# A change to a kernel

A Trainium2 kernel in raw Bass. Each change is traced through the code before it is run; then its result is given, and at the end why.

## The inputs

From the reference program:

~~~python
D_MODEL = 1024
BATCH = 1
SEQ = 256
DEPTH = 2
GRID_W = 64
CTX_LEN = 256
D_MIX = D_MODEL
GROUP_W = D_MIX // 4
GLA_HEADS = 4
GLA_DV = GROUP_W // GLA_HEADS
GLA_DK = GLA_DV // 2
GLA_QK_W = GLA_HEADS * GLA_DK
GLA_GATE_RANK = 16
GLA_GATE_NORM = 16.0
GLA_CHUNK = 64
CONF_WIDTH = 31
SC_WIDTH = 3
POOL_WINDOWS = (2, 4, 8, 16)
POOL_GROUPS = 4
POOL_GW = GROUP_W // POOL_GROUPS
N_GROUPS = 4
EXPERTS_PER_GROUP = 8
N_EXPERTS = N_GROUPS * EXPERTS_PER_GROUP
TOP_K_INNER = 2
D_EXPERT = D_MODEL // 2
MOE_BLOCK = 256
NORM_EPS = 1e-6
IN_SPLITS = (GLA_QK_W, GLA_QK_W, GROUP_W, GROUP_W, GLA_GATE_RANK, GLA_GATE_RANK,
             2 * GROUP_W, GROUP_W, GROUP_W, GROUP_W, GROUP_W)
N_IN = 2 * GLA_QK_W + 2 * GLA_GATE_RANK + 8 * GROUP_W
kernel_name = 'hybrid_parallel_group_flow_block'
_drawn_inputs = setup_inputs
def setup_inputs(seed: int = 0) -> dict:
    key = jax.random.key(seed)
    keys = iter(jax.random.split(key, 32))
    def rnd(shape, scale):
        return jax.random.normal(next(keys), shape, jnp.float32) * scale
    L, D = DEPTH, D_MODEL
    return {
        'x': rnd((BATCH, SEQ, D), 1.0),
        'c': rnd((BATCH, D), 1.0),
        'ctx': rnd((BATCH, CTX_LEN, D), 1.0),
        'c_ctx': rnd((D,), 1.0),
        'w_mod': rnd((L, D, 6 * D), 0.5 * D ** -0.5),
        'b_mod': rnd((L, 6 * D), 0.02),
        'g_norm1': 1.0 + rnd((L, D), 0.05),
        'g_norm2': 1.0 + rnd((L, D), 0.05),
        'w_in': rnd((L, D, N_IN), D ** -0.5),
        'gla_w_gate_f': rnd((L, GLA_GATE_RANK, GLA_QK_W), GLA_GATE_RANK ** -0.5),
        'gla_b_gate_f': rnd((L, GLA_QK_W), 0.1),
        'gla_w_gate_b': rnd((L, GLA_GATE_RANK, GLA_QK_W), GLA_GATE_RANK ** -0.5),
        'gla_b_gate_b': rnd((L, GLA_QK_W), 0.1),
        'gla_g_out': 1.0 + rnd((L, GROUP_W), 0.05),
        'conf_w_dw': rnd((L, CONF_WIDTH, GROUP_W), CONF_WIDTH ** -0.5),
        'conf_b_dw': rnd((L, GROUP_W), 0.02),
        'conf_ln_g': 1.0 + rnd((L, GROUP_W), 0.05),
        'conf_ln_b': rnd((L, GROUP_W), 0.02),
        'sc_w_dw': rnd((L, SC_WIDTH, GROUP_W), SC_WIDTH ** -0.5),
        'pool_w': rnd((L, POOL_GROUPS, POOL_GW, POOL_GW), POOL_GW ** -0.5),
        'pool_scale': 1.0 + rnd((L, GROUP_W), 0.1),
        'w_out': rnd((L, D_MIX, D), D_MIX ** -0.5),
        'router_w_group': rnd((L, D, N_GROUPS), D ** -0.5),
        'router_b_group': rnd((L, N_GROUPS), 0.01),
        'router_w_expert': rnd((L, D, N_EXPERTS), D ** -0.5),
        'router_b_expert': rnd((L, N_EXPERTS), 0.01),
        'expert_w_in': rnd((L, N_EXPERTS, D, 2 * D_EXPERT), D ** -0.5),
        'expert_w_out': rnd((L, N_EXPERTS, D_EXPERT, D), D_EXPERT ** -0.5),
        'g_final': 1.0 + rnd((D,), 0.05),
    }
def setup_inputs(seed=0):
    import zlib
    import numpy as np
    out = dict(_drawn_inputs(seed))
    spreads = {}
    factors = {'c_ctx': 2.983,
     'gla_w_gate_f': 2.752,
     'gla_b_gate_f': 5.475,
     'gla_w_gate_b': 3.403,
     'gla_b_gate_b': 8.0,
     'gla_g_out': 5.184,
     'conf_b_dw': 5.134,
     'conf_ln_g': 5.796,
     'conf_ln_b': 21.34,
     'router_b_group': 14.404,
     'router_b_expert': 21.91,
     'pool_scale': 3.177}
    for name, (base, spread) in spreads.items():
        noise = np.random.default_rng([zlib.crc32(name.encode()), seed]).standard_normal(out[name].shape)
        drawn = base * np.exp(spread * noise) if base else spread * noise
        out[name] = jnp.asarray(drawn.astype(out[name].dtype))
    for name, factor in factors.items():
        out[name] = (out[name] * factor).astype(out[name].dtype)
    return out
~~~

## The kernel

This version passes the check below. Parts that the changes do not touch are left out, as marked.

~~~python
import numpy as np
from contextlib import ExitStack
import concourse.bass as bass
from concourse import mybir
ALU = mybir.AluOpType
ACT = mybir.ActivationFunctionType
F32 = mybir.dt.float32
BF16 = mybir.dt.bfloat16
I32 = mybir.dt.int32
U32 = mybir.dt.uint32
AX_X = mybir.AxisListType.X
P = 128
D = 1024
KT = D // P
DEPTH = 2
SEQ = 256
CTX = 256
XT_TILES = SEQ // P
TILES = (SEQ + CTX) // P
GRID_W = 64
ROWS = SEQ // GRID_W
# ... lines 22 to 27 left out
GATE_NORM = 16.0
# ... lines 29 to 34 left out
NG = 4
EPG = 8
NE = NG * EPG
# ... lines 38 to 45 left out
V_CB, V_LG, V_LB, V_SC, V_PS = CONF_K, CONF_K + 1, CONF_K + 2, CONF_K + 3, CONF_K + 3 + SC_K
# ... lines 47 to 50 left out
PADW = 8
PX = GRID_W + 2 * PADW
POOL_X = ROWS * PX
# ... lines 54 to 58 left out
    at = 0
# ... lines 60 to 66 left out
CONST_N = _const_layout()
# ... lines 68 to 110 left out
def gla_steps(l):
    nt = layer_tiles(l)
    last = nt - 1
    steps = [("scores", 0), ("scores", 1), ("pre", 0, 0), ("pre", 0, 1), ("o", 0), ("mod", 10), ("mod", 11)]
    for t in range(1, nt):
        if t + 1 < nt:
            steps.append(("scores", t + 1))
        steps.append(("o", t))
        if t == 1:
            steps.append(("modT", 5))
# ... lines 121 to 134 stand in the diff
    for name, *args in gla_steps(l):
        if name == "scores":
# ... lines 137 to 142 stand in the diff
            jobs.append(((name, *args), readers[name]))
    return jobs
def psum_jobs(l, opened=False):
    nt = layer_tiles(l)
    jobs = []
    norms = [(("norm", 0, k), "AD"[k % 2]) for k in range(KT)]
# ... lines 149 to 155 stand in the diff
    jobs += [(("vec",), "D")]
# ... lines 157 to 166 left out
    jobs += [(("mod", 8), "A"), (("mod", 9), "A")]
# ... lines 168 to 180 stand in the diff
class PsumJobs:
    def __init__(self, jobs):
        self.keys = [k for k, _ in jobs]
        self.readers = [c for _, c in jobs]
        self.at = {k: i for i, k in enumerate(self.keys)}
# ... lines 186 to 192 left out
        self.last = {}
        self.where = {}
        self.next = 0
    def lay_out(self, order):
        held = {b: -1 for b in range(8)}
        for key in order:
# ... lines 199 to 205 left out
        self.where = {}
    def add(self, key, slot):
        self.count[slot] += 16
        self.where[key] = (slot, self.count[slot])
def stream(l):
    keys = [(l, "win", n) for n in (0, 1, 2, 4, 3)] + [(l, "mod", 4), (l, "mod", 5)]
    if l == 0:
        keys = [(0, "mod", 0)] + keys[0:1] + [(0, "mod", n) for n in (1, 2, 3)] + keys[1:]
    keys += [(l, "wout", 0)] * (l == 0) + [(l, "mod", 6), (l, "mod", 7)] + [(l, "wout", 0)] * (l > 0)
    keys += [(l, "mod", 8), (l, "mod", 9), (l, "wout", 1), (l, "mod", 10), (l, "mod", 11)]
    if l + 1 < DEPTH:
        keys += [(l + 1, "mod", n) for n in range(4)]
    return keys
# ... lines 219 to 225 left out
def build(nc, t_in, out):
    ctx = ExitStack()
    with ctx:
        def sb(name, shape, dt=F32):
            return ctx.enter_context(nc.sbuf_tensor(name, shape, dt))
        def sem(name):
            return ctx.enter_context(nc.semaphore(name))
        SLOT = 4 * D
        ring = sb("ring", [P, 6 * SLOT])
        X = sb("resid", [P, TILES, D])
# ... lines 236 to 241 left out
        cst = sb("cst", [P, CONST_N])
# ... lines 243 to 249 left out
        wrt = sb("wrt", [P, KT, NE + NG])
# ... lines 251 to 254 left out
        modv = sb("modv", [P, 2, 2, 2, KT])
# ... lines 256 to 267 left out
        banks = ctx.enter_context(nc.psum_tensor("bank", [P, 8, 512], F32))
        PS = [banks[:, i, :] for i in range(8)]
        hd = nc.dram_tensor("h_rows", [4 * TILES * P, QTR], F32, kind="Internal").ap()
        gd = nc.dram_tensor("gate_rows", [2 * 2 * DEPTH, D], F32, kind="Internal").ap()
        def const(name, parts=P):
            a, n = CONST_COLS[name]
            return cst[0:parts, a:a + n]
# ... lines 275 to 277 left out
        def bc(ap, axis, n):
            v = ap.unsqueeze(axis)
            shape = list(v.shape)
            shape[axis] = n
            return v.broadcast_to(shape)
        ident = const("ident")
        ones = const("ones")
        slot = [ring[:, s * SLOT:(s + 1) * SLOT] for s in range(6)] + [states[:, :], work[:, 6144 - SLOT:], actT[:, :]]
        aT = actT[:, :].rearrange("p (k t) -> p k t", k=KT)
        bg_rows = actT[0:3 * KT * DEPTH, 0:P]
        xn = work[:, 0:4096].rearrange("p (t d) -> p t d", t=TILES)
# ... lines 289 to 299 left out
        S = states[:, :].rearrange("p (i c n) -> p i c n", i=2, c=NCH)
# ... lines 301 to 303 left out
        htok = states[:, 0:4096].rearrange("p (t d) -> p t d", t=TILES)
# ... lines 305 to 320 left out
        sm = Small()
        ss = sm(TILES)
        rstd = sm(TILES)
        sso = sm(TILES * HEADS)
        ro = sm(TILES * HEADS)
# ... lines 326 to 332 stand in the diff
        pos = sm(2 * TILES).rearrange("p (j t) -> p j t", j=2)
        cnt = sm(17)
# ... lines 335 to 341 left out
        lgT = work[:, 3072:3584]
# ... lines 343 to 347 left out
        made, read_a, read_d = sem("made"), sem("read_a"), sem("read_d")
        slot_ready = [sem(f"slot_ready{s}") for s in range(9)]
        s_c = sem("conditions_loaded")
        s_cst = sem("constants_loaded")
# ... lines 352 to 365 left out
        s_modv = sem("modulation_ready")
        s_gvec = sem("gate_columns_ready")
        s_ss = sem("squares_summed")
        s_rstd = sem("rstd_ready")
        s_so, s_ro = sem("o_squares_summed"), sem("o_rstd")
        s_xn = sem("normed")
# ... lines 372 to 379 left out
        s_qbd = sem("q_by_heads")
# ... lines 381 to 386 stand in the diff
        s_M = sem("choices_ready")
# ... lines 388 to 396 left out
        b_idx, b_xs, b_t1, b_xeT, b_hid, b_raw, b_t2, b_sil, b_hT, b_out, b_ye, b_sel, b_scA, b_scB, b_evA, b_evB = [
            [sem(f"b_{n}{l}") for l in range(DEPTH)] for n in b_names]
# ... lines 399 to 407 left out
        jobs = PsumJobs([j for l in range(DEPTH) for j in psum_jobs(l)])
        jobs.lay_out([k for l in range(DEPTH) for k, _ in psum_jobs(l, opened=True)])
        chunks = Ring()
# ... lines 411 to 417 left out
        LAYER_T = [layer_tiles(l) for l in range(DEPTH)]
        def take(eng, l, *key):
            i = jobs.at[(l,) + key]
            eng.wait_ge(made, i + 1)
            return PS[jobs.where[(l,) + key]]
        def done(ins, who, l, *key):
            i = jobs.at[(l,) + key]
            jobs.taken[who].append(i)
            assert jobs.taken[who] == sorted(jobs.taken[who]) and jobs.upto[i][who] == len(jobs.taken[who]), key
            return ins.then_inc(read_a if who == "A" else read_d, 1)
        def got(eng, who, l, *key):
            eng.wait_ge(read_a if who == "A" else read_d, jobs.upto[jobs.at[(l,) + key]][who])
# ... lines 430 to 436 left out
        def norm_base(l, n):
            return sum(TILES + LAYER_T[i] for i in range(l)) + TILES * n
        wmod = [t_in["w_mod"][l].rearrange("(p k) n -> p k n", k=KT) for l in range(DEPTH)]
        win = [t_in["w_in"][l].rearrange("(k p) n -> p k n", k=KT) for l in range(DEPTH)]
        wout = [t_in["w_out"][l].rearrange("(k p) n -> p k n", p=P) for l in range(DEPTH)]
# ... lines 442 to 457 left out
        def route(dve, link, tt, ts, stt, quarter, first_tokens, l, nt):
            N = nt * P
# ... lines 460 to 470 stand in the diff
            link(red(gm, lg, ALU.max))
# ... lines 472 to 475 left out
            link(red(cm, c4, ALU.max))
# ... lines 477 to 484 stand in the diff
                link(stt(t2, t1, 0.0, rev32, ALU.is_ge, ALU.mult))
# ... lines 486 to 518 left out
                done(dve.tensor_copy(xtab[0:1, 3 * PLACES:3 * PLACES + 1], bank[0:1, 2 * NE:2 * NE + 1]), "D", l, "blocks")
# ... lines 520 to 522 left out
                done(dve.tensor_copy(ahead_of[0:NE, :], bank[0:NE, 0:2]), "D", l, "blocks")
# ... lines 524 to 544 left out
            for j in range(2):
# ... lines 546 to 554 stand in the diff
            if not more:
                bank = take(dve, l, "lists")
                done(dve.tensor_copy(xrow[0:1, 0:3 * PLACES + 2], bank[0:1, 0:3 * PLACES + 2]), "D", l, "lists")
# ... lines 558 to 574 left out
            ts(gtab[:, 0:MAX_BLOCKS], f0, const("qrow"), None, ALU.add).then_inc(s_tab, 1)
# ... lines 576 to 581 stand in the diff
# ... lines 582 to 590 left out
        def load_modulation(eng, l):
            b = t_in["b_mod"][l].rearrange("(i p k) -> p i k", p=P, k=KT)
            eng.dma_start(bmod[:, :, :], b).then_inc(s_mpar, 16)
            eng.dma_start(gnorm[:, :], t_in["g_norm2"][l].rearrange("(p k) -> p k", k=KT)).then_inc(s_mpar, 16)
# ... lines 595 to 624 left out
        def _(sp):
# ... lines 626 to 629 left out
            for l in range(DEPTH):
# ... lines 631 to 665 left out
                def expert_chunk(e, c, s):
# ... lines 667 to 672 left out
                    sp.dma_start(dst, src).then_inc(slot_ready[s], 16)
                if l + 1 < DEPTH:
                    ahead = (0, 1), (0, 0), (0, 2), (2, 1), (1, 0), (2, 0), (2, 2), (1, 1), (1, 2)
                else:
# ... lines 677 to 709 stand in the diff
                with sp.Fori(1, NE // 3 if l + 1 < DEPTH else turns_in_all(sp)) as turn:
# ... lines 711 to 715 left out
            for t in range(XT_TILES):
                sp.wait_ge(s_fin, t + 1)
                sp.dma_start(out[0, t * P:(t + 1) * P, :], X[:, t, :]).then_inc(s_out, 16)
            sp.wait_ge(s_out, 16 * XT_TILES)
# ... lines 720 to 722 left out
            def link(ins):
                steps[0] += 1
                ins.then_inc(s_pool, 1)
                pool.wait_ge(s_pool, steps[0])
# ... lines 727 to 846 left out
        def _(act):
            steps = [0]
            def link(ins):
                steps[0] += 1
                ins.then_inc(s_act, 1)
                act.wait_ge(s_act, steps[0])
            def copy(o, i, func=ACT.Copy, **kw):
                return act.activation(o, i, func, **kw)
            act.dma_start(cst[:, 0:INV], t_in["consts"][:, 0:INV]).then_inc(s_cst, 16)
# ... lines 856 to 862 left out
# ... lines 863 to 868 stand in the diff
                rows = msb[:, :].rearrange("p (k q) -> p k q", k=KT)[:, :, 64 * (n % 2):64 * (n % 2 + 1)]
                done(copy(rows, bank[:, :].rearrange("p (q k) -> p k q", k=KT)), "A", l, "mod", n)
            def quarter_rows(l, q, name):
                half = slice(512 * (q % 2), 512 * (q % 2 + 1))
                done(copy(msb[:, half], take(act, l, name, q)), "A", l, name, q)
            def root_of_squares(l, n, t):
                if n == 1:
                    act.wait_ge(s_res, sum(LAYER_T[:l]) + t + 1)
                elif l and t < LAYER_T[l - 1]:
                    act.wait_ge(s_comb, 2 * l - 1 + (t // 2 if LAYER_T[l - 1] == TILES else t))
                    act.wait_ge(s_gend, l)
# ... lines 880 to 902 stand in the diff
                vs = 2 if l < DEPTH - 1 else 1
# ... lines 904 to 915 stand in the diff
                            part = aT[:, 2 * q, 256 * v:256 * v + 256]
                            ins = copy(part, part, ACT.Identity, bias=modv[:, 0, 0, v, 2 * q:2 * q + 1],
                                       scale=modv[:, 0, 1, v, 2 * q:2 * q + 1])
# ... lines 919 to 925 stand in the diff
# ... lines 926 to 991 left out
                def squares(t):
                    bank = take(act, l, "o", t)
                    sq = ex[:, t % 2, 0:2, :].rearrange("p t c -> p (t c)")
                    if t >= 2:
                        act.wait_ge(s_y, sum(LAYER_T[:l]) + t - 1)
                    done(copy(sq, bank[:, 0:256], ACT.Square), "A", l, "o", t)
                    act.wait_ge(s_so, n_y + t + 1)
# ... lines 999 to 1015 stand in the diff
                    for h in range(2):
                        bank = take(act, l, "htok", t, h)
                        done(copy(htok[:, t, 512 * h:512 * (h + 1)], bank[:, :]), "A", l, "htok", t, h)
# ... lines 1019 to 1026 stand in the diff
                copy(rr[3][:, 0:nt], rr[2][:, 0:nt], ACT.Exp).then_inc(s_eg, 1)
# ... lines 1028 to 1030 left out
                for b in range(2):
                    bank = take(act, l, "first", b)
                    copy(xg[:, b, :], bank[:, 0:QTR]).then_inc(s_xg, 1)
# ... lines 1034 to 1036 left out
                with act.Fori(0, count) as k:
                    act.wait_ge(b_hid[l], k + 1)
                    copy(raw, PS[1][:, 0:256]).then_inc(b_raw[l], 1)
                    act.wait_ge(b_t2[l], k + 1)
# ... lines 1041 to 1047 stand in the diff
            tr = pe.transpose
            freed = {"A": 0, "D": 0}
            def clear(l, *key):
                p = jobs.last[(l,) + key]
                if p >= 0:
                    for c in jobs.readers[p]:
                        if jobs.upto[p][c] > freed[c]:
                            freed[c] = jobs.upto[p][c]
                            pe.wait_ge(read_a if c == "A" else read_d, freed[c])
                return PS[jobs.where[(l,) + key]]
            def open_(l, *key):
                i = jobs.at[(l,) + key]
                assert i == jobs.next, (key, jobs.keys[jobs.next])
                jobs.next += 1
                return clear(l, *key)
# ... lines 1063 to 1071 left out
            def mod_product(l, n, name="mod"):
                w = chunk(l + (name == "next"), "mod", n)
                bank = open_(l, name, n)
                for k in range(KT):
                    g = 32 * (k % 4)
                    ins = mm(bank[g:g + 32, :], csil[:, k, :], w[:, k, :], start=k < 4, stop=k >= 4)
                ins.then_inc(made, 1)
            def mod_T(l, i, name="mod"):
                got(pe, "A", l, name, 2 * i + 1)
                for h in range(2):
                    bank = open_(l, name + "T", i, h)
# ... lines 1083 to 1100 stand in the diff
                def quarter_T(q):
                    got(pe, "A", 0, "mod", q)
                    bank = open_(0, "modT", q)
                    for j in range(4):
# ... lines 1105 to 1114 stand in the diff
                        if key == ("cgate", 0):
# ... lines 1116 to 1118 left out
                    return ins.then_inc(made, 1)
# ... lines 1120 to 1134 stand in the diff
                                         start=k == 0, stop=k == KT - 1, skip_group_check=True)
# ... lines 1136 to 1282 left out
                def product(bank, t, h, ks):
                    wa, wb = chunk(l, "wout", 0), chunk(l, "wout", 1)
                    for k in ks:
                        w = wa if k >= 4 else wb
                        ins = mm(bank[:, :], branch[k][:, t * P:(t + 1) * P], w[:, k % 4, 512 * h:512 * h + 512],
                                 start=k == 4, stop=k == 1, skip_group_check=True)
                    return ins
                def project_local(t, h):
# ... lines 1291 to 1315 stand in the diff
                for t in range(nt):
# ... lines 1317 to 1319 left out
                for t in range(nt):
                    for h in range(2):
                        bank = open_(l, "htok", t, h)
# ... lines 1323 to 1330 stand in the diff
                for t in range(nt):
# ... lines 1332 to 1474 left out
        def _(dve):
# ... lines 1476 to 1480 left out
            def link(ins):
                dve.wait_ge(s_dve, step(ins))
# ... lines 1483 to 1485 left out
            def invert_rms(l, n, t):
                dve.wait_ge(s_ss, norm_base(l, n) + t + 1)
                dve.reciprocal(rstd[:, t:t + 1], rstd[:, t:t + 1]).then_inc(s_rstd, 1)
# ... lines 1489 to 1493 left out
                ins.then_inc(then, 1)
# ... lines 1495 to 1502 stand in the diff
                stt(modv[:, 0, 1, :, ks], modv[:, 0, 1, :, ks], 1.0, bc(first_bg[:, l, 2, ks], 1, 2), ALU.add,
                    ALU.mult).then_inc(s_quarter, 1)
                dve.wait_ge(s_quarter, 4 * l + q + 1)
            def shift_scale(l, i):
                for h in range(2):
                    bank = take(dve, l, "modT", i, h)
                    rows = bank[:, :].rearrange("p (k g c) -> p c k g", k=4, g=4)[:, 0:2, :, :]
                    done(dve.tensor_reduce(mt[:, :, 4 * h:4 * h + 4], rows, AX_X, ALU.add), "D", l, "modT", i, h)
# ... lines 1511 to 1517 left out
                else:
# ... lines 1519 to 1532 stand in the diff
                    for o in [0] + [s * a for a in range(1, c + 1) for s in (-1, 1)]:
# ... lines 1534 to 1567 left out
            for l in range(DEPTH):
# ... lines 1569 to 1577 left out
                for t in range(TILES):
                    invert_rms(l, 0, t)
# ... lines 1580 to 1587 stand in the diff
                            k = 2 * q + 1
# ... lines 1589 to 1597 stand in the diff
                    ins = tt(glu[:, m, 0:N], bank[:, 0:N], sg[:, m, 0:N], ALU.mult)
# ... lines 1599 to 1687 left out
                def rows(t):
# ... lines 1689 to 1697 left out
                    dve.tensor_reduce(so, sq, AX_X, ALU.add).then_inc(s_so, 1)
# ... lines 1699 to 1704 left out
                    tt(g, sq.rearrange("p h v -> p (h v)"), g, ALU.mult).then_inc(s_y, 1)
# ... lines 1706 to 1715 stand in the diff
                    ins = tt(tmp, bank[:, :], gates[:, t // XT_TILES, c], ALU.mult)
# ... lines 1717 to 1720 left out
                        ins.then_inc(s_res, 1)
# ... lines 1722 to 1734 stand in the diff
                route(dve, link, tt, ts, stt, quarter, lambda: tokens(0), l, nt)
                whole = nt == XT_TILES
                def turn(k):
                    if not whole:
                        dve.wait_ge(b_scA[l], k + 1)
# ... lines 1740 to 1781 left out
def kernel(**inputs):
# ... lines 1783 to 1787 left out
    arrays, args = {}, {}
# ... lines 1789 to 1791 left out
        args[name] = nc.dram_tensor(f"in_{name}", a.shape, _mybir.dt.from_np(a.dtype), kind="ExternalInput").ap()
    arrays["in_consts"] = constants()
    args["consts"] = nc.dram_tensor("in_consts", (P, CONST_N), F32, kind="ExternalInput").ap()
# ... lines 1795 to 1798 left out
~~~

## The check

Each version is built for the chip and then run in the instruction-level simulator with its race detector on. The run must end, and the outputs must be finite and agree with the reference within bounds. A version can fail by a data race, a semaphore race, a deadlock, NaN or inf, wrong values, a read of memory that it has not written, or a refusal by the build. The simulator fills memory that was never written with NaN and refuses most reads of bytes that still belong to an earlier tile. The race detector takes semaphore waits and drains, with what follows from them, as order. Queue order serves between TensorE's matmuls and transposes, except in the row-tile case below; on another engine it does not order a compute instruction's write after an earlier compute instruction's read, whatever the distance. It also counts as data races, when nothing orders them, two engines on one PSUM bank and 32-partition quadrant, reads included; two matmuls from different row tiles of one tiling mode into one bank and quadrant; and two Pool instructions in which different Q7 cores both read or both write the same 16 partitions, the cores being counted from each operand's start partition. A wait on an engine's compute instruction covers its earlier compute instructions. Most reads of SBUF or PSUM bytes last written under another tensor's name are refused, padding included.

## Change 1, to the kernel above

~~~diff
--- before.py
+++ after.py
@@ -121,14 +121,20 @@
         if t == 3:
             steps.append(("nextT", 0))
         steps += [("ty", t - 1), ("pre", t, 0)]
-        if t == last:
-            steps.append(("ty", t))
-        steps += [("pre", t, 1), ("out", t - 1, 0), ("out", t - 1, 1)]
+        outs = [("out", t - 1, 0), ("out", t - 1, 1)]
+        if t < last:
+            steps += [("pre", t, 1)] + outs
+        elif nt == XT_TILES:
+            steps += outs + [("rms", 0), ("ty", t), ("pre", t, 1), ("turn", 0), ("modu", 0)]
+        else:
+            steps += [("rms", 0), ("rms", 1), ("ty", t), ("pre", t, 1), ("turn", 0), ("modu", 0)] + outs + [("rms", 2)]
         if t == 2:
             steps += [("next", 0), ("next", 1)]
-    return steps + [("out", last, 0), ("out", last, 1)]
+    return steps + [("out", last, 0), ("out", last, 1), ("rms", last)]
 def turned_jobs(name, i):
     return [((name, i, 0), "D"), ((name, i, 1), "D")]
+def half_jobs(half):
+    return [(("norm", 1, half, j), "AD"[j % 2]) for j in range(KT // 2)]
 def scan_jobs(l, opened):
     readers = {"mod": "A", "next": "A", "o": "AD", "ty": "A", "out": "D", "pre": "D"}
     jobs = []
@@ -137,6 +143,10 @@
             jobs += [(("score", args[0], 0), "D"), (("score", args[0], 1), "D")]
         elif name in ("modT", "nextT"):
             jobs += turned_jobs(name, args[0])
+        elif name == "turn":
+            jobs += half_jobs(args[0])
+        elif name in ("rms", "modu"):
+            continue
         elif name == "pre" and opened:
             jobs.append((("out", *args), "D"))
         elif name != "pre" and not (name == "out" and opened):
@@ -149,7 +159,8 @@
     gated = [(("cgate", 0), "A"), (("ca", 0), "D"), (("cgate", 1), "A"), (("ca", 1), "D")]
     if l == 0:
         quarters = [[(("mod", q), "A"), (("modT", q), "D")] for q in range(4)]
-        jobs += [(("bg",), "D")] + norms + quarters[0] + gated * opened
+        jobs += [(("bg",), "D")] + norms[0:KT - 1] * opened + quarters[0][0:1] + norms[0:KT - 1] * (not opened)
+        jobs += quarters[0][1:] + norms[KT - 1:] + gated * opened
         jobs += quarters[1] + quarters[2] + quarters[3] + gated * (not opened)
     else:
         jobs += norms + gated
@@ -168,13 +179,12 @@
     jobs += [(("tq", 0), "A"), (("tk", 0), "A")] + turned_jobs("modT", 4) + [(("tq", 1), "A"), (("tk", 1), "A")]
     jobs += [(("kv", t, par), "D") for t in (2, 3, 0, 1) for par in range(2)]
     jobs += scan_jobs(l, opened)
-    jobs += [(("norm", 1, k), "AD"[k % 2]) for k in range(KT)]
-    jobs += [(("router",), "A"), (("routerT",), "D")]
-    jobs += [(("htok", t, h), "A") for t in range(nt) for h in range(2)]
     more = l + 1 < DEPTH
-    jobs += [(("next", 2), "A")] * more + [(("cnt",), "D"), (("pos",), "D"), (("blocks",), "D")]
+    jobs += [(("router",), "A")] * opened + [(("next", 2), "A")] * more + half_jobs(1) + [(("router",), "A")] * (not opened)
+    jobs += [(("routerT",), "D")] + [(("htok", t, h), "A") for t in range(nt) for h in range(2)]
+    jobs += [(("cnt",), "D"), (("pos",), "D"), (("blocks",), "D")]
     jobs += [(("next", 3), "A")] * more + [(("first", 0), ""), (("first", 1), "")]
-    jobs += (turned_jobs("nextT", 1) if more else [(("lists",), "D")]) + [(("tables",), "D")]
+    jobs += ([(k, "") for k, _ in turned_jobs("nextT", 1)] if more else [(("lists",), "D")]) + [(("tables",), "D")]
     return [((l,) + k, c) for k, c in jobs]
 BANK_OF = {("blocks",): 1, ("next", 3): 2, ("first", 0): 4, ("first", 1): 5, ("nextT", 1, 0): 6, ("nextT", 1, 1): 7,
            ("lists",): 2,           ("tables",): 3}
@@ -326,7 +336,6 @@
         warm = sm(1)
         dec = sm(2 * NCH).rearrange("p (i c) -> p i c", i=2)
         mt = sm(2 * KT).rearrange("p (v k) -> p v k", v=2)
-        logit = sm(TILES * (NE + NG)).rearrange("p (t n) -> p t n", t=TILES)
         r4 = [sm(TILES * NG).rearrange("p (t n) -> p t n", t=TILES) for _ in range(4)]
         rr = [sm(TILES) for _ in range(8)]
         wt = sm(2 * TILES).rearrange("p (j t) -> p j t", j=2)
@@ -381,6 +390,7 @@
         s_both = sem("masked_scores_of_both_directions")
         s_y = sem("gla_rows_ready")
         s_res = sem("residual_added")
+        s_pre = sem("last_local_projection_made")
         s_ddh = sem("exp_input_ready")
         s_eg = sem("group_exp_ready")
         s_hd = sem("h_rows_stored")
@@ -460,11 +470,8 @@
             red = lambda o, i, op: dve.tensor_reduce(o, i, AX_X, op)
             small_t = lambda z: z[:, 0:nt]
             big_t = lambda z: z[:, 0:nt, :]
-            bank = take(dve, l, "routerT")
-            ins = dve.tensor_copy(big_t(logit), bank[:, 0:nt * (NE + NG)].rearrange("p (t n) -> p t n", t=nt))
-            done(ins, "D", l, "routerT")
-            got(dve, "D", l, "routerT")
-            lg, le = big_t(logit)[:, :, NE:], big_t(logit)[:, :, 0:NE]
+            logit = take(dve, l, "routerT")[:, 0:nt * (NE + NG)].rearrange("p (t n) -> p t n", t=nt)
+            lg, le = logit[:, :, NE:], logit[:, :, 0:NE]
             gm, cm, dv, e2, den, pg, v1, v2 = [small_t(z) for z in rr]
             d4, e4, c4, o4 = [big_t(z) for z in r4]
             rev4, rev32 = bc(const("rev4"), 1, nt), bc(const("rev32"), 1, nt)
@@ -477,8 +484,9 @@
             link(tt(o4, c4, bc(cm, 2, NG), ALU.is_equal))
             link(ts(o4, o4, 1.0, BIG, ALU.subtract, ALU.mult))
             lm, t1, t2, oh1, oh2, M = [big_t(z) for z in l32]
-            link(tt(lm.rearrange("p t (g e) -> p t g e", g=NG), le.rearrange("p t (g e) -> p t g e", g=NG),
-                    bc(o4, 3, EPG), ALU.add))
+            done(tt(lm.rearrange("p t (g e) -> p t g e", g=NG), le.rearrange("p t (g e) -> p t g e", g=NG),
+                    bc(o4, 3, EPG), ALU.add), "D", l, "routerT")
+            got(dve, "D", l, "routerT")
             for top, (v, oh) in enumerate(((v1, oh1), (v2, oh2))):
                 link(red(v, lm, ALU.max))
                 link(tt(t1, lm, bc(v, 2, NE), ALU.subtract))
@@ -546,9 +554,6 @@
                 n = slice(j * nt, (j + 1) * nt)
                 ins = tt(rows2[:, n, 1, :], inblk[:, n, :], bc(wt[:, j, 0:nt], 2, MAX_BLOCKS), ALU.mult)
             ins.then_inc(s_oneh, 1)
-            if l + 1 < DEPTH:
-                for h in range(2):
-                    quarter(l + 1, 2 + h, l, "nextT", 1, h)
             first_tokens()
             first_at, count_at, expert_at = [slice(PLACES * i, PLACES * (i + 1)) for i in range(3)]
             in_all, turns = slice(3 * PLACES, 3 * PLACES + 1), slice(3 * PLACES + 1, 3 * PLACES + 2)
@@ -576,6 +581,9 @@
             ts(tabt[:, :], bank[:, 0:MAX_BLOCKS], -1.0, None, ALU.add)
             ins = dve.tensor_copy(tabw[:, :], bank[:, MAX_BLOCKS:2 * MAX_BLOCKS])
             done(ins, "D", l, "tables")
+            if l + 1 < DEPTH:
+                for h in range(2):
+                    quarter(l + 1, 2 + h, l, "nextT", 1, h)
         def blocks_before(eng, at):
             return eng.value_load(xtab[0:1, bass.ds(at, 1)], min_val=1, max_val=MAX_BLOCKS)
         def blocks_in_all(eng):
@@ -677,33 +685,33 @@
                     ahead = (0, 0), (2, 0), (0, 1), (0, 2), (2, 1), (2, 2), (1, 0), (1, 1), (1, 2)
                 for e, c in ahead:
                     s = expert_slot(e, c)
-                    if s < 4:
-                        key = [k for k in stream(l) if chunks.where[k][0] == s][-1]
+                    key = [k for k in stream(l) if chunks.where[k][0] == s][-1] if s < 4 else None
+                    if s == 5 or key == (l, "wout", 0):
+                        sp.wait_ge(s_pre, l + 1)
+                    elif s < 4:
                         sp.wait_ge(made, jobs.at[last_use(key)] + 1)
                     elif s == 4:
                         sp.wait_ge(made, jobs.at[(l, "o", LAYER_T[l] - 1)] + 1)
-                    elif s < 6:
-                        sp.wait_ge(made, jobs.at[(l, "out", LAYER_T[l] - 1, 1)] + 1)
                     elif s == 8:
                         sp.wait_ge(made, jobs.at[(l, "htok", LAYER_T[l] - 1, 1)] + 1)
                     elif s == 6:
+                        got(sp, "D", l, "routerT")
+                        if l + 1 < DEPTH:
+                            load_modulation(sp, l + 1)
+                            load_params(sp, l + 1)
                         sp.wait_ge(s_hd, 16 * sum(LAYER_T[:l + 1]))
                         sp.wait_ge(made, jobs.at[(l, "first", 1)] + 1)
                     else:
                         sp.wait_ge(made, jobs.at[(l, "tables")] + 1)
                         sp.wait_ge(s_tab, l + 1)
                     expert_chunk(e, c, s)
-                got(sp, "D", l, "routerT")
-                if l + 1 < DEPTH:
-                    load_modulation(sp, l + 1)
-                    load_params(sp, l + 1)
-                else:
+                if l + 1 == DEPTH:
                     sp.dma_start(gfin, t_in["g_final"].rearrange("(o d) -> o d", o=1).broadcast_to([P, D])).then_inc(s_gf, 16)
                 def refill(at, j):
                     gone = blocks_before(sp, at - 2)
                     e = at if l + 1 < DEPTH else expert_at(sp, at)
                     for c in range(3):
-                        sp.wait_ge(b_out[l] if c == 2 else b_hid[l], gone + 0)
+                        sp.wait_ge((b_scA, b_hid, b_out)[c][l], gone + 0)
                         sp.sem_inc(s_paced, 1)
                         expert_chunk(e, c, expert_slot(j, c))
                 sp.wait_ge(s_xt, l + 1)
@@ -863,6 +871,8 @@
             act.wait_ge(s_c, 32)
             for v in range(2):
                 act.activation(csil[:, :, v], craw[:, v, :], ACT.Silu).then_inc(s_csil, 1)
+            act.wait_ge(s_cst, 16)
+            act.activation(warm, const("eps"), ACT.Sqrt)
             load_modulation(act, 0)
             def mod_rows(l, n):
                 bank = take(act, l, "mod", n)
@@ -880,23 +890,34 @@
                 scratch = xn[:, t, :] if n else work[:, 4096 + 1024 * (t % 2):5120 + 1024 * (t % 2)]
                 link(act.activation(scratch, X[:, t, :], ACT.Square, accum_out=ss[:, t:t + 1]))
                 copy(rstd[:, t:t + 1], ss[:, t:t + 1], ACT.Sqrt, bias=const("eps"), scale=1.0 / D).then_inc(s_ss, 1)
-            def norm(l, n, tiles):
+            def norm(l, tiles):
                 for t in range(tiles):
-                    if l == n == 0 and t % XT_TILES == 0:
+                    if l == 0 and t % XT_TILES == 0:
                         act.wait_ge(s_in[t // XT_TILES], 16)
-                    root_of_squares(l, n, t)
-                    if n == 1:
-                        act.wait_ge(s_rstd, norm_base(l, n) + t + 1)
-                        act.activation(xn[:, t, :], X[:, t, :], ACT.Copy,
-                                       scale=rstd[:, t:t + 1]).then_inc(s_xn, 1)
-            def modulate(l, n, tiles):
+                    root_of_squares(l, 0, t)
+            def second_norm(l, t):
+                root_of_squares(l, 1, t)
+                act.wait_ge(s_rstd, norm_base(l, 1) + t + 1)
+                act.activation(xn[:, t, :], X[:, t, :], ACT.Copy, scale=rstd[:, t:t + 1]).then_inc(s_xn, 1)
+            def modulate(l):
                 for k in range(0, KT, 2):
-                    bank = take(act, l, "norm", n, k)
-                    for v in range(2 if tiles == TILES else 1):
+                    bank = take(act, l, "norm", 0, k)
+                    for v in range(2):
                         ins = act.activation(aT[:, k, 256 * v:256 * v + 256], bank[:, 256 * v:256 * v + 256],
-                                             ACT.Identity, bias=modv[:, n, 0, v, k:k + 1],
-                                             scale=modv[:, n, 1, v, k:k + 1])
-                    done(ins, "A", l, "norm", n, k)
+                                             ACT.Identity, bias=modv[:, 0, 0, v, k:k + 1],
+                                             scale=modv[:, 0, 1, v, k:k + 1])
+                    done(ins, "A", l, "norm", 0, k)
+            def modulate_half(l, half):
+                act.wait_ge(s_modv, l + 1)
+                W = LAYER_T[l] * P // 2
+                v = half if W == 2 * P else 0
+                for j in range(0, KT // 2, 2):
+                    bank = take(act, l, "norm", 1, half, j)
+                    for i in range(2):
+                        k = 2 * j + i
+                        ins = act.activation(aT[:, k, W * half:W * (half + 1)], bank[:, W * i:W * (i + 1)], ACT.Identity,
+                                             bias=modv[:, 1, 0, v, k:k + 1], scale=modv[:, 1, 1, v, k:k + 1])
+                    done(ins, "A", l, "norm", 1, half, j)
             for l in range(DEPTH):
                 nt = LAYER_T[l]
                 N = nt * P
@@ -904,12 +925,14 @@
                 n_y = sum(LAYER_T[:l])
                 if l == 0:
                     act.wait_ge(s_cst, 16)
-                norm(l, 0, TILES)
+                norm(l, TILES)
                 if l == 0:
+                    quarter_rows(0, 0, "mod")
                     for k in range(0, KT, 2):
                         done(copy(aT[:, k, :], take(act, 0, "norm", 0, k)), "A", 0, "norm", 0, k)
                     for q in range(4):
-                        quarter_rows(0, q, "mod")
+                        if q:
+                            quarter_rows(0, q, "mod")
                         got(act, "A", 0, "norm", 0, 2 * q)
                         act.wait_ge(s_quarter, q + 1)
                         for v in range(2):
@@ -919,7 +942,7 @@
                         ins.then_inc(s_even, 1)
                 else:
                     act.wait_ge(s_quarter, 8)
-                    modulate(l, 0, TILES)
+                    modulate(l)
                 for m in range(2):
                     bank = take(act, l, "cgate", m)
                     done(copy(sg[:, m, 0:N], bank[:, 0:N], ACT.Sigmoid), "A", l, "cgate", m)
@@ -999,17 +1022,19 @@
                     so = sso[:, HEADS * t:HEADS * (t + 1)]
                     copy(so, so, ACT.Sqrt, bias=const("eps"), scale=1.0 / DV).then_inc(s_ro, 1)
                 stages = {"o": squares, "ty": rows_T, "mod": lambda n: mod_rows(l, n),
-                          "next": lambda q: quarter_rows(l, q, "next")}
+                          "next": lambda q: quarter_rows(l, q, "next"),
+                          "rms": lambda t: second_norm(l, t), "modu": lambda half: modulate_half(l, half)}
                 for k in gla_steps(l):
                     if k[0] in stages:
                         stages[k[0]](k[1])
-                norm(l, 1, nt)
-                act.wait_ge(s_modv, l + 1)
-                modulate(l, 1, nt)
+                if l + 1 < DEPTH:
+                    quarter_rows(l, 2, "next")
+                modulate_half(l, 1)
                 bank = take(act, l, "router")
                 for g in range(2):
                     rows = slice(64 * g, 64 * g + NE + NG)
-                    ins = copy(lgT[0:NE + NG, N // 2 * g:N // 2 * (g + 1)], bank[rows, 0:N // 2], ACT.Identity,
+                    ins = copy(lgT[0:NE + NG, 0:N].rearrange("p (u g i) -> p g u i", g=2, i=P)[:, g, :, :],
+                               bank[rows, 0:N // 2].rearrange("p (u i) -> p u i", i=P), ACT.Identity,
                                bias=rbias[rows, :])
                 done(ins, "A", l, "router")
                 for t in range(nt):
@@ -1019,8 +1044,6 @@
                     got(act, "A", l, "htok", t, 1)
                     dst = hd[4 * P * t:4 * P * (t + 1), :].rearrange("(p h) n -> p (h n)", h=4)
                     act.dma_start(dst, htok[:, t, :]).then_inc(s_hd, 16)
-                if l + 1 < DEPTH:
-                    quarter_rows(l, 2, "next")
                 act.wait_ge(s_ddh, 2 * l + 1)
                 copy(r4[1][:, 0:nt, :], r4[0][:, 0:nt, :], ACT.Exp).then_inc(s_eg, 1)
                 act.wait_ge(s_ddh, 2 * l + 2)
@@ -1041,7 +1064,7 @@
                     gate_T = PS[2][:, 0:256].rearrange("p (i n) -> p i n", i=2)[:, :, 0:2 * BLK]
                     copy(sil, gate_T, ACT.Silu).then_inc(b_sil[l], 1)
                 act.activation(warm, const("eps"), ACT.Sqrt)
-            norm(DEPTH, 0, XT_TILES)
+            norm(DEPTH, XT_TILES)
         @block.tensor
         def _(pe):
             mm = pe.matmul
@@ -1083,18 +1106,44 @@
                     for k in range(4):
                         ins = tr(bank[:, k * P:(k + 1) * P], msb[:, (4 * h + k) * P:(4 * h + k + 1) * P], ident)
                     ins.then_inc(made, 1)
-            def norm_T(l, n, tiles):
-                for t in range(tiles):
-                    pe.wait_ge(s_xn, norm_base(l, n) + t + 1)
+            def norm_T(l):
+                for t in range(TILES):
+                    pe.wait_ge(s_xn, norm_base(l, 0) + t + 1)
                     for k in range(KT):
-                        bank = PS[jobs.where[(l, "norm", n, k)]] if t else open_(l, "norm", n, k)
-                        if n:
-                            v = xn[:, t, :].rearrange("p (q k) -> p k q", k=KT)[:, k, :]
-                        else:
-                            v = xn[:, t, k * P:(k + 1) * P]
-                        ins = tr(bank[:, t * P:(t + 1) * P], v, ident)
-                        if t == tiles - 1:
+                        bank = PS[jobs.where[(l, "norm", 0, k)]] if t else open_(l, "norm", 0, k)
+                        ins = tr(bank[:, t * P:(t + 1) * P], xn[:, t, k * P:(k + 1) * P], ident)
+                        if t == TILES - 1:
                             ins.then_inc(made, 1)
+            def in_order(*key):
+                assert jobs.at[key] == jobs.next, key
+                jobs.next += 1
+                return PS[jobs.where[key]]
+            def half_T(l, half):
+                per = LAYER_T[l] // 2
+                for i in range(per):
+                    t = per * half + i
+                    pe.wait_ge(s_xn, norm_base(l, 1) + t + 1)
+                    for j in range(KT // 2):
+                        if i == 0:
+                            clear(l, "norm", 1, half, j)
+                        bank = PS[jobs.where[(l, "norm", 1, half, j)]]
+                        for kk in range(2):
+                            v = xn[:, t, :].rearrange("p (q k) -> p k q", k=KT)[:, 2 * j + kk, :]
+                            a = (kk * per + i) * P
+                            ins = tr(bank[:, a:a + P], v, ident)
+                        if i == per - 1:
+                            in_order(l, "norm", 1, half, j)
+                            ins.then_inc(made, 1)
+            def router_half(l, half):
+                per = LAYER_T[l] // 2
+                bank = PS[jobs.where[(l, "router")]]
+                for k in range(KT):
+                    got(pe, "AD"[k // 2 % 2], l, "norm", 1, half, k // 2)
+                    for t in range(per * half, per * (half + 1)):
+                        g, u = 64 * (t % 2), P * (t // 2)
+                        ins = mm(bank[g:g + NE + NG, u:u + P], wrt[:, k, :], aT[:, k, t * P:(t + 1) * P], start=k == 0,
+                                 stop=k == KT - 1, skip_group_check=True)
+                return ins
             for l in range(DEPTH):
                 nt = LAYER_T[l]
                 N = nt * P
@@ -1105,10 +1154,31 @@
                         a = 512 * (q % 2) + j * P
                         ins = tr(bank[:, j * P:(j + 1) * P], msb[:, a:a + P], ident)
                     ins.then_inc(made, 1)
-                norm_T(l, 0, TILES)
                 if l == 0:
-                    mod_product(0, 0)
+                    def turned(t, k):
+                        return tr(PS[jobs.where[(0, "norm", 0, k)]][:, t * P:(t + 1) * P], xn[:, t, k * P:(k + 1) * P],
+                                  ident)
+                    for t in range(TILES):
+                        pe.wait_ge(s_xn, t + 1)
+                        if t == TILES - 1:
+                            mod_product(0, 0)
+                        for k in range(KT - 1):
+                            if t == 0:
+                                clear(0, "norm", 0, k)
+                            ins = turned(t, k)
+                            if t == TILES - 1:
+                                in_order(0, "norm", 0, k)
+                                ins.then_inc(made, 1)
                     quarter_T(0)
+                    open_(0, "norm", 0, KT - 1)
+                    for t in range(TILES):
+                        ins = turned(t, KT - 1)
+                    ins.then_inc(made, 1)
+                    bank = clear(0, "cgate", 0)
+                    for _ in range(3):
+                        mm(bank[:, :], ident, cst[:, 0:512], start=True, stop=True)
+                else:
+                    norm_T(l)
                 def channels(w, m, *key):
                     bank = open_(l, *key)
                     for k in range(KT):
@@ -1120,15 +1190,14 @@
                 w = chunk(l, "win", 0)
                 if l == 0:
                     gated = [(2, ("cgate", 0)), (0, ("ca", 0)), (3, ("cgate", 1)), (1, ("ca", 1))]
-                    for a, key in gated:
+                    for a, key in gated[1:]:
                         clear(0, *key)
                     for q in range(4):
                         if q == 2:
                             pe.wait_ge(s_win0, 16)
                         for i, (a, key) in enumerate(gated):
                             if q == 3:
-                                assert jobs.at[(0,) + key] == jobs.next
-                                jobs.next += 1
+                                in_order(0, *key)
                             for k in (2 * q, 2 * q + 1):
                                 pe.wait_ge(s_odd if k % 2 else s_even, q + 1)
                                 ins = mm(PS[jobs.where[(0,) + key]][:, :], w[:, k, a * P:(a + 1) * P], aT[:, k, :],
@@ -1291,25 +1360,26 @@
                     if t == h == 0:
                         got(pe, "D", l, "pm", 1)
                         pe.wait_ge(s_yc, 2 * (l + 1))
-                    product(clear(l, "out", t, h), t, h, (4, 5, 6, 7, 2, 3))
+                    ins = product(clear(l, "out", t, h), t, h, (4, 5, 6, 7, 2, 3))
+                    if t == nt - 1 and h:
+                        ins.then_inc(s_pre, 1)
                 def project_scan(t, h):
                     got(pe, "A", l, "ty", t)
-                    i = jobs.at[(l, "out", t, h)]
-                    assert i == jobs.next
-                    jobs.next += 1
-                    product(PS[jobs.where[(l, "out", t, h)]], t, h, (0, 1)).then_inc(made, 1)
+                    product(in_order(l, "out", t, h), t, h, (0, 1)).then_inc(made, 1)
                 stages = {"scores": scores, "o": outputs, "ty": rows_T, "out": project_scan, "pre": project_local,
                           "mod": lambda n: mod_product(l, n), "modT": lambda i: mod_T(l, i),
-                          "next": lambda n: mod_product(l, n, "next"), "nextT": lambda i: mod_T(l, i, "next")}
+                          "next": lambda n: mod_product(l, n, "next"), "nextT": lambda i: mod_T(l, i, "next"),
+                          "turn": lambda half: half_T(l, half)}
                 for name, *args in gla_steps(l):
-                    stages[name](*args)
-                norm_T(l, 1, nt)
-                bank = open_(l, "router")
-                for k in range(KT):
-                    got(pe, "AD"[k % 2], l, "norm", 1, k)
-                    for g in range(2):
-                        ins = mm(bank[64 * g:64 * g + NE + NG, 0:N // 2], wrt[:, k, :],
-                                 aT[:, k, N // 2 * g:N // 2 * (g + 1)], start=k == 0, stop=k == KT - 1)
+                    if name in stages:
+                        stages[name](*args)
+                clear(l, "router")
+                router_half(l, 0)
+                if l + 1 < DEPTH:
+                    mod_product(l, 2, "next")
+                half_T(l, 1)
+                ins = router_half(l, 1)
+                in_order(l, "router")
                 ins.then_inc(made, 1)
                 got(pe, "A", l, "router")
                 bank = open_(l, "routerT")
@@ -1323,8 +1393,6 @@
                         for k in range(4):
                             ins = tr(bank[:, k * P:(k + 1) * P], aT[:, 4 * h + k, t * P:(t + 1) * P], ident)
                         ins.then_inc(made, 1)
-                if l + 1 < DEPTH:
-                    mod_product(l, 2, "next")
                 pe.wait_ge(s_M, l + 1)
                 M = l32[5]
                 bank = open_(l, "cnt")
@@ -1495,8 +1563,12 @@
             def quarter(l, q, at, *key):
                 half = mt[:, :, 4 * (q % 2):4 * (q % 2) + 4]
                 rows = take(dve, at, *key)[:, :].rearrange("p (j g c) -> p c j g", j=4, g=4)[:, 0:2, :, :]
-                done(dve.tensor_reduce(half, rows, AX_X, ALU.add), "D", at, *key)
-                got(dve, "D", at, *key)
+                ins = dve.tensor_reduce(half, rows, AX_X, ALU.add)
+                if "D" in jobs.readers[jobs.at[(at,) + key]]:
+                    done(ins, "D", at, *key)
+                    got(dve, "D", at, *key)
+                else:
+                    link(ins)
                 ks = slice(2 * q, 2 * q + 2)
                 link(tt(modv[:, 0, :, :, ks], half.rearrange("p v (i k) -> p i v k", i=2),
                         bc(first_bg[:, l, 0:2, ks], 2, 2), ALU.add))
@@ -1519,14 +1591,25 @@
                     link(tt(mt, mt, b, ALU.add))
                     stt(modv[:, 1, 1, :, :], mt, 1.0, bc(gnorm[:, :], 1, 2), ALU.add,
                         ALU.mult).then_inc(s_modv, 1)
-            def modulate(l, n, tiles):
+            def modulate(l):
                 for k in range(1, KT, 2):
-                    bank = take(dve, l, "norm", n, k)
-                    for v in range(2 if tiles == TILES else 1):
+                    bank = take(dve, l, "norm", 0, k)
+                    for v in range(2):
                         c = slice(256 * v, 256 * v + 256)
-                        ins = ts(aT[:, k, c], bank[:, c], modv[:, n, 1, v, k:k + 1], modv[:, n, 0, v, k:k + 1],
+                        ins = ts(aT[:, k, c], bank[:, c], modv[:, 0, 1, v, k:k + 1], modv[:, 0, 0, v, k:k + 1],
                                  ALU.mult, ALU.add)
-                    done(ins, "D", l, "norm", n, k)
+                    done(ins, "D", l, "norm", 0, k)
+            def modulate_half(l, half):
+                dve.wait_ge(s_modv, l + 1)
+                W = LAYER_T[l] * P // 2
+                v = half if W == 2 * P else 0
+                for j in range(1, KT // 2, 2):
+                    bank = take(dve, l, "norm", 1, half, j)
+                    for i in range(2):
+                        k = 2 * j + i
+                        ins = ts(aT[:, k, W * half:W * (half + 1)], bank[:, W * i:W * (i + 1)],
+                                 modv[:, 1, 1, v, k:k + 1], modv[:, 1, 0, v, k:k + 1], ALU.mult, ALU.add)
+                    done(ins, "D", l, "norm", 1, half, j)
             def taps(dst, src, m, row, width, both, bias):
                 c = width // 2
                 def part(kind):
@@ -1580,8 +1663,10 @@
                     dve.wait_ge(s_rstd, norm_base(l, 0) + t + 1)
                     ts(xn[:, t, :], X[:, t, :], rstd[:, t:t + 1], None, ALU.mult).then_inc(s_xn, 1)
                 if l == 0:
-                    for k in range(1, KT, 2):
+                    def plain(k):
                         done(dve.tensor_copy(aT[:, k, :], take(dve, 0, "norm", 0, k)), "D", 0, "norm", 0, k)
+                    for k in (1, 3, 5):
+                        plain(k)
                     for q in range(4):
                         quarter(0, q, 0, "modT", q)
                         for v in range(2):
@@ -1589,9 +1674,11 @@
                             part = aT[:, k, 256 * v:256 * v + 256]
                             ins = ts(part, part, modv[:, 0, 1, v, k:k + 1], modv[:, 0, 0, v, k:k + 1], ALU.mult, ALU.add)
                         ins.then_inc(s_odd, 1)
+                        if q == 0:
+                            plain(KT - 1)
                 else:
                     dve.wait_ge(s_quarter, 8)
-                    modulate(l, 0, TILES)
+                    modulate(l)
                 for m in range(2):
                     bank = take(dve, l, "ca", m)
                     got(dve, "A", l, "cgate", m)
@@ -1706,10 +1793,6 @@
                 def residual(t, h):
                     if t == h == 0:
                         dve.wait_ge(s_gb, 16 * (l + 1))
-                    elif t == nt - 1 and h:
-                        invert_rms(l, 1, t - 1)
-                    elif t and t == nt - 2:
-                        invert_rms(l, 1, h)
                     bank = take(dve, l, "out", t, h)
                     tmp = ex[:, 2 + h, :, :].rearrange("p t c -> p (t c)")
                     c = slice(512 * h, 512 * h + 512)
@@ -1722,13 +1805,12 @@
                 def turned_next(i):
                     for h in range(2):
                         quarter(l + 1, 2 * i + h, l, "nextT", i, h)
-                order = [k for k in gla_steps(l) if k[0] in ("o", "out", "modT", "nextT")]
-                stages = {"o": rows, "out": residual, "modT": lambda i: shift_scale(l, i), "nextT": turned_next}
-                for name, *args in order:
-                    stages[name](*args)
-                invert_rms(l, 1, nt - 1)
-                dve.wait_ge(s_modv, l + 1)
-                modulate(l, 1, nt)
+                stages = {"o": rows, "out": residual, "modT": lambda i: shift_scale(l, i), "nextT": turned_next,
+                          "rms": lambda t: invert_rms(l, 1, t), "modu": lambda half: modulate_half(l, half)}
+                for name, *args in gla_steps(l):
+                    if name in stages:
+                        stages[name](*args)
+                modulate_half(l, 1)
                 def tokens(k):
                     dve.wait_ge(b_t1[l], k + 2)
                     dve.tensor_copy(xeT, PS[0][:, 0:256].rearrange("p (i n) -> p i n", i=2)).then_inc(b_xeT[l], 1)
~~~

### Trace

1. Hunks in order.
- `gla_steps`, `scan_jobs`, `half_jobs`: the second norm is split into halves ("rms", "turn", "modu") inside the scan; "pre"/"out" are reordered.
- `psum_jobs`: layer 0 opens norms 0..6 before `mod 0`; "router" opens before "next 2" and half 1; `nextT 1` loses its reader.
- `logit` leaves the small buffer and is read from the "routerT" bank.
- `quarter(l+1, 2+h)` moves behind "tables".
- SP: new `s_pre` gates slot 5 and `wout 0`; parameter loads move to s==6; refill c==0 waits on `b_scA`.
- ACT, PE, DVE: matching stages, a `warm` Sqrt, three extra matmuls into the `cgate 0` bank, and a new `lgT` layout.

2. Steps for nt=4, t=3: o3, nextT 0, ty2, pre(3,0), rms0, rms1, ty3, pre(3,1), turn 0, modu 0, out(2,0), out(2,1), rms2, out(3,0), out(3,1), rms3. Does rms1 wait on a residual that comes later? out(1,*) stands at t=2, so `s_res` for tiles 0 and 1 comes from earlier DVE work. For nt=2, t=1: outs of tile 0, rms0, ty1, pre(1,1), turn 0, modu 0, out(1,*), rms1. rms0 follows out(0,1). ACT and DVE filter one list, and DVE's `invert_rms` follows the `s_ss` that ACT raises in the same order. No cycle is visible.

3. Banks at turn 0, layer 0: open are out(2,0), out(2,1), out(3,0), out(3,1), plus four norm banks, eight in all. Earlier holders such as ty3 and nextT 0 are read before modu 0 on their reader's queue. The out jobs have higher indices than the norm jobs, so a free-oldest choice avoids them; the choosing lines of `lay_out` are left out. In layer 1 only two outs are open.

4. Job order in PE: `clear(router)`, `router_half(0)`, "next 2" opened, half 1, then `in_order(router)`. The list gives next 2, norm 1 1 0..3, router. ACT marks done: norm 1 0 0, 1 0 2, next 2, norm 1 1 0, 1 1 2, router; this is sorted. DVE: norm 1 0 1, 1 0 3, outs, norm 1 1 1, 1 1 3, routerT. The list agrees.

5. Layer 0 start: seven norm banks and `mod 0` make eight, with bg freed by then. PE at t=3 issues `mod_product(0, 0)` before the first `in_order`; the list is bg, mod 0, norms 0..6, modT 0, norm 7. ACT runs `quarter_rows(0, 0)` first, so PE's `got(pe, "A", 0, "mod", q)` in `quarter_T(0)` is met before any norm copy. DVE does plain 1, 3, 5, then quarter 0 (modT 0), then plain 7, sorted. ACT's q=0 turn waits on `s_quarter`, which does not need norm 7. No cycle.

6. Index check in `half_T`: bank columns `(kk * per + i) * P`. With per=2: kk=0 at 0 and 128, kk=1 at 256 and 384; `modulate_half` reads W=256 wide at 0 and 256 for k=2j, 2j+1. With per=1: 0 and 128, W=128. v = half for four tiles, 0 for two, as tiles 0, 1 and tiles 2, 3 need. Readers: `"AD"[k // 2 % 2]` is the parity of j. Correct.

7. Router: tile t goes to rows 64*(t%2), columns 128*(t//2); `lgT` unpacks `(u g i)`, so t = 2u+g. For t=3: row 64, column 128, token 384. Half 1 restarts with `start=k == 0` in a bank that holds finished half 0. Does that damage half 0? The Trainium skill's PSUM page says `first_mm` clears written-bits, not data, and half 0's groups ended at k=7. Within a half, t and t+1 use rows 0–35 and 64–99, different quadrants. Values hold.

8. `routerT` from PSUM: `lg` reductions have one PSUM input; `tt(lm, le, o4)` has one PSUM and one SBUF input, which is legal. The bank is released by `done` on that last reader, and `got(dve, "D", l, "routerT")` replaces the link before `red(v, lm)`. No other DVE `done` lies between in job order. `got(sp, "D", l, "routerT")` still precedes the parameter load.

9. Extra matmuls: `mm(bank[:, :], ident, cst[:, 0:512])` follow `clear(0, "cgate", 0)`; the real group opens with a start and overwrites. PE already uses `ident`, from the first load `cst[:, 0:INV]`. Whether INV reaches 512 stands in left-out layout lines. Every group starts afresh, so values do not matter, only whether the columns are loaded.

10. `s_pre`: one increment per layer on the last matmul of `product(..., (4,5,6,7,2,3))` for t=nt-1, h=1; the values are 1 and 2, as waited. `wa` (wout 0) serves k>=4 only, and `project_scan` uses k=0, 1 with `wb`, so refilling wout 0's slot is safe. Slot 5 is safe only if branches 0 and 1 lie elsewhere; that alias is left out.

11. `nextT 1` with reader "": DVE reads banks 6 and 7 after "tables", linked on its own semaphore. PE's next write there lies in the expert loop. If that write hangs on a DVE signal of turn 0 (as `b_hT` would be), it follows route on the same engine. If it is the scatter behind `b_scA`, it could overlap. The loop's PE lines are left out, so this stays open.

12. Refill c==0: DVE's `dve.wait_ge(b_scA[l], k + 1)` at turn k fits one increment per turn, so the count `gone` would mean the earlier turns have passed that point. Two things are unseen: whether it follows the chunk 0 products, and whether it also rises when `whole`. Nothing printed contradicts either.

13. Earlier `xn` and `aT` writes during the scan: xn is work columns 0..4095. msb WAR: ACT's `quarter_rows(l, 2, "next")` waits for `made` of next 2, which PE issues after nextT 0's reads; the skill has matmuls completing in program order, so that wait covers them. aT's earlier PE readers precede turn 0, whose `made` both modulators wait on. Other aliases of work in the scan are left out.

14. Forecast: every printed order, index and count closes. The riskiest access is the late read of banks 6 and 7 without a tracked reader, closed if the loop's write depends on DVE's turn; the line that supports it is `route(...)` standing before `turn` on DVE. Next come slot 5's early refill and the `b_scA` pacing. A failure would most likely be a data race; a pass is somewhat more likely.

Verdict before the run: it passes the check (chance of passing: 62 in 100).

### Result

The version passed the check. It also gave the right result on a Trainium2 chip.

## Why change 1 passed

A near version failed with a data race:

~~~text
PsumBankConflict: PSUM bank conflict (core 0): Activation READ(bank) and the earlier DVE READ(bank) both use PSUM bank 3, partitions 0-31, and nothing orders them: the earlier instruction is DVE instruction #263 and engine Activation is only synchronized with DVE instructions through #262.
[cut]
~~~

From that version to this one (the hunks that bear on the fault; one other is left out):

~~~diff
--- before.py
+++ after.py
@@ -135,5 +135,5 @@
     return [((name, i, 0), "D"), ((name, i, 1), "D")]
 def half_jobs(half):
-    return [(("norm", 1, half, j), "AD") for j in range(KT // 2)]
+    return [(("norm", 1, half, j), "AD"[j % 2]) for j in range(KT // 2)]
 def scan_jobs(l, opened):
     readers = {"mod": "A", "next": "A", "o": "AD", "ty": "A", "out": "D", "pre": "D"}
@@ -912,9 +912,11 @@
                 W = LAYER_T[l] * P // 2
                 v = half if W == 2 * P else 0
-                for k in range(0, KT, 2):
-                    bank = take(act, l, "norm", 1, half, k // 2)
-                    ins = act.activation(aT[:, k, W * half:W * (half + 1)], bank[:, 0:W], ACT.Identity,
-                                         bias=modv[:, 1, 0, v, k:k + 1], scale=modv[:, 1, 1, v, k:k + 1])
-                    done(ins, "A", l, "norm", 1, half, k // 2)
+                for j in range(0, KT // 2, 2):
+                    bank = take(act, l, "norm", 1, half, j)
+                    for i in range(2):
+                        k = 2 * j + i
+                        ins = act.activation(aT[:, k, W * half:W * (half + 1)], bank[:, W * i:W * (i + 1)], ACT.Identity,
+                                             bias=modv[:, 1, 0, v, k:k + 1], scale=modv[:, 1, 1, v, k:k + 1])
+                    done(ins, "A", l, "norm", 1, half, j)
             for l in range(DEPTH):
                 nt = LAYER_T[l]
@@ -1602,9 +1604,11 @@
                 W = LAYER_T[l] * P // 2
                 v = half if W == 2 * P else 0
-                for k in range(1, KT, 2):
-                    bank = take(dve, l, "norm", 1, half, k // 2)
-                    ins = ts(aT[:, k, W * half:W * (half + 1)], bank[:, W:2 * W], modv[:, 1, 1, v, k:k + 1],
-                             modv[:, 1, 0, v, k:k + 1], ALU.mult, ALU.add)
-                    done(ins, "D", l, "norm", 1, half, k // 2)
+                for j in range(1, KT // 2, 2):
+                    bank = take(dve, l, "norm", 1, half, j)
+                    for i in range(2):
+                        k = 2 * j + i
+                        ins = ts(aT[:, k, W * half:W * (half + 1)], bank[:, W * i:W * (i + 1)],
+                                 modv[:, 1, 1, v, k:k + 1], modv[:, 1, 0, v, k:k + 1], ALU.mult, ALU.add)
+                    done(ins, "D", l, "norm", 1, half, j)
             def taps(dst, src, m, row, width, both, bias):
                 c = width // 2
~~~

The easiest place to break is the split of each half-norm bank between two engines. A bank now holds two k blocks, at `(kk * per + i) * P`. `"AD"[j % 2]` gives the whole bank to one reader: ACT loops `range(0, KT // 2, 2)`, DVE `range(1, KT // 2, 2)`, and each reads both blocks through `bank[:, W * i:W * (i + 1)]`.

The near version listed "AD" for every bank: ACT read `bank[:, 0:W]` while DVE read `bank[:, W:2 * W]`. The columns are disjoint, yet both lie in one bank and one set of quadrants, and nothing ordered the two reads: each engine's `take` waits only for `made`. The message reports that kind of pair, an Activation read against DVE instruction #263 on bank 3, partitions 0-31. It does not name the lines, but the two `modulate_half` reads are the only PSUM reads that the printed hunks change, and the version with them changed passes.

The deciding rule is in the message and in the Trainium skill's PSUM page alike: two engines on one bank and quadrant collide, reads included. The page measured that on trn2. The near version on a chip is not run.

The trace in hindsight. The forecast was right. Step 6 decided it: the columns 0, 128, 256, 384 for per=2 and 0, 128 for per=1 recount, and "the parity of j" is the division of readers that the near version lacked. The step checked values and matching readers, though, and never asked about two engines reading one bank.

Steps 3, 9, 10, 11, 12 and 13 rested in part on left-out lines; 11 guessed at the loop's signal. The pass leaves no race, unwritten read or wrong value from these in the simulator's run, and the chip gave the right result; the unseen lines that order them remain unquoted.

To carry over. When a change packs two blocks into one PSUM bank for ACT and DVE to read, check that each bank has one reading engine or that the reads are ordered; disjoint columns do not help within a quadrant.
